# A change to a kernel

A Trainium2 kernel in Tile. Each change is traced through the code before it is run; then its result is given, and at the end why.

## The inputs

From the reference program:

~~~python
D_MODEL = 1024
BATCH = 1
SEQ = 1024
DEPTH = 2
GRID_W = 64
CTX_LEN = 256
N_MIXERS = 2
EPS = 1e-6
S5_GC = 16
S5_G = D_MODEL // S5_GC
S5_P = 64
MLA_H = 16
MLA_NOPE = 64
MLA_ROPE = 32
MLA_V = 64
MLA_QL = D_MODEL // 2
MLA_KVL = D_MODEL // 4
MLA_QK = MLA_NOPE + MLA_ROPE
ROPE_BASE = 10000.0
Q_BLOCK = 128
FFN_HIDDEN = ((8 * D_MODEL + 3 * 256 - 1) // (3 * 256)) * 256
kernel_name = 'hybrid_s5_mla_adaln_prefix_trunk'
_drawn_inputs = setup_inputs
def setup_inputs(seed: int = 0) -> dict:
    key = jax.random.key(seed)
    ks = iter(jax.random.split(key, 64))
    f32 = jnp.float32
    D = D_MODEL
    NA = (DEPTH + 1) // 2
    NB = DEPTH // 2
    def nrm(shape, scale):
        return jax.random.normal(next(ks), shape, f32) * scale
    n = jnp.arange(S5_P, dtype=f32)
    return {
        'x': nrm((BATCH, SEQ, D), 1.0),
        'c': nrm((BATCH, D), 1.0),
        'ctx': nrm((BATCH, CTX_LEN, D), 1.0),
        'c_ctx': nrm((D,), 1.0),
        'mod_w': nrm((DEPTH, D, 6 * D), 0.5 * D ** -0.5),
        'mod_b': nrm((DEPTH, 6 * D), 0.02),
        'norm_mix': 1.0 + nrm((DEPTH, D), 0.02),
        'norm_ffn': 1.0 + nrm((DEPTH, D), 0.02),
        'ffn_w_in': nrm((DEPTH, D, 2 * FFN_HIDDEN), D ** -0.5),
        'ffn_w_out': nrm((DEPTH, FFN_HIDDEN, D), FFN_HIDDEN ** -0.5),
        's5_w_in': nrm((NA, D, D), D ** -0.5),
        's5_A_re': -0.5 + nrm((NA, 2, S5_G, S5_P), 0.01),
        's5_A_im': math.pi * n + nrm((NA, 2, S5_G, S5_P), 0.01),
        's5_log_step': jax.random.uniform(next(ks), (NA, 2, S5_G), f32, math.log(1e-3), math.log(1e-1)),
        's5_B_re': nrm((NA, 2, S5_G, S5_P, S5_GC), (2 * S5_GC) ** -0.5),
        's5_B_im': nrm((NA, 2, S5_G, S5_P, S5_GC), (2 * S5_GC) ** -0.5),
        's5_C_re': nrm((NA, 2, S5_G, S5_GC, S5_P), S5_P ** -0.5),
        's5_C_im': nrm((NA, 2, S5_G, S5_GC, S5_P), S5_P ** -0.5),
        's5_D': nrm((NA, D), 1.0),
        's5_w_glu': nrm((NA, D, 2 * D), D ** -0.5),
        's5_w_out': nrm((NA, D, D), D ** -0.5),
        'mla_w_in': nrm((NB, D, MLA_QL + MLA_KVL + MLA_ROPE), D ** -0.5),
        'mla_q_a_norm': 1.0 + nrm((NB, MLA_QL), 0.02),
        'mla_kv_a_norm': 1.0 + nrm((NB, MLA_KVL), 0.02),
        'mla_w_q_b': nrm((NB, MLA_QL, MLA_H * MLA_QK), MLA_QL ** -0.5),
        'mla_w_kv_b': nrm((NB, MLA_KVL, MLA_H * (MLA_NOPE + MLA_V)), MLA_KVL ** -0.5),
        'mla_q_norm': 1.0 + nrm((NB, MLA_QK), 0.02),
        'mla_k_norm': 1.0 + nrm((NB, MLA_QK), 0.02),
        'mla_w_o': nrm((NB, MLA_H * MLA_V, D), (MLA_H * MLA_V) ** -0.5),
    }
def setup_inputs(seed=0):
    import zlib
    import numpy as np
    out = dict(_drawn_inputs(seed))
    spreads = {}
    factors = {'ctx': 7.948,
     'c_ctx': 3.31,
     'norm_mix': 8.0,
     'norm_ffn': 6.52,
     's5_A_re': 8.0,
     's5_A_im': 3.028,
     's5_log_step': 3.649,
     's5_B_re': 4.44,
     's5_B_im': 4.391,
     's5_C_re': 4.298,
     's5_C_im': 4.118,
     'mla_q_a_norm': 8.0,
     'mla_kv_a_norm': 8.0,
     'mla_w_q_b': 2.831,
     'mla_q_norm': 8.0,
     'mla_k_norm': 8.0}
    for name, (base, spread) in spreads.items():
        noise = np.random.default_rng([zlib.crc32(name.encode()), seed]).standard_normal(out[name].shape)
        drawn = base * np.exp(spread * noise) if base else spread * noise
        out[name] = __import__('jax').numpy.asarray(drawn.astype(out[name].dtype))
    for name, factor in factors.items():
        out[name] = (out[name] * factor).astype(out[name].dtype)
    return out
~~~

## The kernel

This version passes the check below. Parts that the changes do not touch are left out, as marked.

~~~python
import math
import numpy as np
import concourse.bass as bass
import concourse.tile as tile
from concourse import mybir
F32 = mybir.dt.float32
F32R = mybir.dt.float32r
I32 = mybir.dt.int32
AF = mybir.ActivationFunctionType
ALU = mybir.AluOpType
AX = mybir.AxisListType
PSUM = bass.MemoryType.PSUM
DRAM = bass.MemoryType.DRAM
D = 1024
SEQ = 1024
CTX = 256
TB = 8
JC = CTX // TB
JL = SEQ // TB
J = JC + JL
# ... lines 21 to 25 left out
C16 = 16
# ... lines 27 to 58 left out
def _constants():
# ... lines 60 to 86 left out
    sg = np.ones((128, 3), np.float32)
# ... lines 88 to 92 left out
def _prepare(inp):
# ... lines 94 to 99 left out
    cc = np.stack([a["c"][0], a["c_ctx"]])
    o["cc"] = cc
    o["cT"] = cc.reshape(2, 8, 128).transpose(2, 1, 0).reshape(128, 16)
    mw = a["mod_w"]
# ... lines 104 to 122 left out
    cr, ci = (a[n][0].transpose(3, 1, 0, 2) for n in ("s5_C_re", "s5_C_im"))
# ... lines 124 to 151 left out
def trunk(tc, I, out, dbg=None):
# ... lines 153 to 166 left out
    V, S, Q, T, D_ = (Engine(*e) for e in zip("VSQTD", (nc.vector, nc.scalar, nc.gpsimd, nc.tensor, nc.sync)))
    dma = D_.dma_start
    def mul(o, a, b, e=V):
        e.tensor_tensor(o, a, b, op=ALU.mult)
    def add(o, a, b, e=V):
# ... lines 172 to 174 left out
    def ts(o, a, s1, s2, o0, o1, e=V):
        e.tensor_scalar(o, a, s1, s2, op0=o0, op1=o1)
    def copy(o, a):
        S.activation(o, a, AF.Copy)
    def gather(o, a):
        Q.dma_start(o, a, accum_op=ALU.add)
    def split(h, l, x):
        S.activation(h, x, AF.Copy)
        V.tensor_tensor(l, x, h.bitcast(F32), op=ALU.subtract)
# ... lines 184 to 188 left out
    def pool(name, bufs=1, side="left", space=None):
        kw = {} if space is None else {"space": space}
        cm = tc.tile_pool(name=name, bufs=bufs, side=side, reuse_waits="tile", **kw)
        p = cm.__enter__()
        opened.append((p, cm))
        return p
    def close(*ps):
        for p in ps:
            i = [k for k, (q, _) in enumerate(opened) if q is p][0]
            opened.pop(i)[1].__exit__(None, None, None)
# ... lines 199 to 207 left out
    def psA(n=2):
        return pp.tile([128, 2, 512], F32, name="psA", tag="psA", bufs=n)
    def psG():
        return psA(4)
    nB = [3]
    def psB(n=None):
        return pp.tile([128, 512], F32, name="psB", tag="psB", bufs=n or nB[0])
    def wblock():
        return wp.tile([128, 2, 512], F32R, name="wb", tag="wb", bufs=6)
# ... lines 217 to 219 left out
    class Weights:
        def __init__(self, specs, ahead=4, raws=3, scratch=None, raw=None):
            self.specs, self.ahead, self.raws, self.scratch, self.raw = specs, ahead, raws, scratch, raw or wraw
# ... lines 223 to 226 left out
        def load(self):
            while len(self.loaded) < len(self.specs):
                aps, n = self.specs[len(self.loaded)]
                if self.held + len(aps) > self.raws:
# ... lines 231 to 233 left out
                for ap in aps:
                    ts_.append(self.raw(len(self.loaded)))
                    dma(ts_[-1][:, :n * 128], ap)
                self.loaded.append(ts_)
        def emit(self):
# ... lines 239 to 248 left out
            w = x.shape[-1]
            split(o[:, 0, :w], o[:, 1, :w], x)
# ... lines 251 to 254 left out
            self.ready.append(o)
        def quarters(self, s, w):
            return [t[:, k * w:k * w + w] for t in self.loaded[s] for k in range(2)]
        def combined(self, s, j, w):
            a11, a12, a21, a22 = self.quarters(s, w)
            if j == 0:
                self.s1, self.s2 = (self.scratch()[:, :w] for _ in range(2))
# ... lines 262 to 271 left out
        def take(self):
            while len(self.ready) < 1 + self.ahead and self.pos < len(self.items):
                self.emit()
            return self.ready.pop(0)
        def whole(self, n):
            return [self.take() for _ in range(-(-n // 4))]
    def weights(specs):
        ws, ns = Weights([((ap,), n) for ap, n in specs]), iter(specs)
        return lambda: ws.whole(next(ns)[1])
    def mm3(outs, w, xs, nk, ks=None):
        for k in range(nk) if ks is None else ks:
            wk = slice(k % 4 * 128, k % 4 * 128 + 128)
            for i, (wpart, part) in enumerate(((1, 0), (0, 1), (0, 0))):
                for n, o in enumerate(outs):
                    T.matmul(o, w[k // 4][:, wpart, wk], xs(k, n)[part],
                             start=(k == 0 and i == 0), stop=(k == nk - 1 and i == 2))
    deferred = []
    def const(name, w, p=cp):
        t = p.tile([128, w], F32, name=name)
        if p is cp:
            deferred.append((t, I[name]))
        else:
            dma(t, I[name])
        return t
    def load_consts():
        for t, ap in deferred:
            dma(t, ap)
        deferred.clear()
# ... lines 300 to 317 left out
    def mod_gain(l, half):
        i = (1 if half == 0 else 4) * 8
        n = 2 * l + half
        V.scalar_tensor_tensor(amul[:, n], modv[l][:, i:i + 8, :], 1.0,
                               gn[:, n * 8:n * 8 + 8, None].to_broadcast([128, 8, 2]),
                               op0=ALU.add, op1=ALU.mult)
    def mshift(l, half, ft, v):
        return modv[l][:, (0 if half == 0 else 24) + ft, v:v + 1]
    def mgate(l, half, ft, v):
        return modv[l][:, (16 if half == 0 else 40) + ft, v:v + 1]
    def single(pst):
        while True:
            t = pst()
            for n in range(t.shape[1]):
                yield t[:, n]
    def square(o, x):
        S.activation(o, x, AF.Square)
    def rstd_of(acc, dim, ncol, nsub, pst, r=None):
        w = ncol // nsub
        for n, o in zip(range(nsub), single(pst)):
            a = acc[:, n * w:n * w + w]
            T.matmul(o[:, :w], ones, a, start=True, stop=True)
            S.activation(a, o[:, :w], AF.Sqrt, bias=eps, scale=1.0 / dim)
        r = acc if r is None else r
        V.reciprocal(r, acc)
        return r
    def halves(t):
        return t.rearrange("p (n w) -> p n w", n=2)
    def psN():
        return psB(8).rearrange("p (n w) -> p n w", n=1)
    behind_of = []
    def modnorm(p, xs, ncol, nsub, ranges, l, half, put, pst, nb=3, spare=None, order=range(8)):
        acc = spare[0] if spare else p.tile([128, ncol], F32, name="acc", tag="nacc", bufs=1)
        if behind_of:
            V.tensor_copy(acc[:, 0:1], behind_of.pop())
        for f in range(8):
            if f == 0:
                square(acc, xs[0])
            else:
                sq = spare[f] if spare else p.tile([128, ncol], F32, name="sq", tag="ns", bufs=nb)
                square(sq, xs[f])
                add(acc, acc, sq, Q)
            if f % 2:
                yield
        r = rstd_of(acc, D, ncol, nsub, pst, spare and spare[1])
        yield
        for ft in order:
            t = xs[ft] if spare else p.tile([128, ncol], F32, name="nt", tag="ns", bufs=nb)
            mul(t, xs[ft], r, (V, Q)[ft // 4])
            for view, v in ranges:
                S.activation(view(t), view(t), AF.Identity, bias=mshift(l, half, ft, v),
                             scale=amul[:, 2 * l + half, ft, v:v + 1])
            put(ft, t)
            yield
    def put_split(h, new):
        def put(ft, t):
            h.append(new())
            split(h[-1][:, 0], h[-1][:, 1], t)
        return put
    def put_seven(p, h, new, w):
        first = {}
        def put(ft, t):
            if ft < 4:
                first[ft] = t
                return
            a = first.pop(ft - 4)
# ... lines 384 to 390 left out
            for k, b in ((0, halves(a)), (2, halves(t)), (4, c)):
                n = b.shape[1]
                split(o[:, k:k + n, 0], o[:, k:k + n, 1], b)
            h.append(o)
        return put
    SEVEN = (0, 2, 4, 6, 5, 1, 3)
    def step(g, n=1):
        for _ in range(n):
            if g is not None:
                next(g, None)
    def mixed(t):
        return t.rearrange("p (t j) -> p t j", j=J)
    R0 = ((lambda t: mixed(t)[:, :, 0:JC], 1), (lambda t: mixed(t)[:, :, JC:J], 0))
    RL = ((lambda t: t, 0),)
    def hl_of(tiles, w):
        return lambda k, n: (tiles[k][:, 0, n * w:n * w + w], tiles[k][:, 1, n * w:n * w + w])
    ubd = [dp.tile([TB, C16, 8, J], F32, name=f"ub{f}") for f in range(8)]
    ybd = [dp.tile([128, TOK], F32, name=f"yb{f}") for f in range(8)]
    ktd = [dp.tile([4, 32, 240], F32, name=f"kd{f}") for f in range(16)]
    xld = dp.tile([128, 8, SEQ], F32, name="xld")
    qd = dp.tile([HEADS, 2, 128, 512], F32, name="qd")
    kd = dp.tile([HEADS, 128, TOK], F32, name="kdr")
    vd = dp.tile([HEADS, 128, 10, 64], F32, name="vd")
    rkd = dp.tile([8, 2, TOK], F32, name="rkd")
# ... lines 415 to 421 stand in the diff
    f8 = sp.tile([128, GD], F32, name="f8")
    bp = [sp.tile([128, TB, GD], F32, name=n) for n in ("bpr", "bpi")]
    cpw = [sp.tile([128, TB, GD], F32, name=n) for n in ("cpr", "cpi")]
    bb1 = sp.tile([128, GD + 1, C16], F32, name="bb1")
    bb2 = sp.tile([128, GD, C16], F32, name="bb2")
    sg = const("sg", 3)
    def frac(o, y, n):
        ts(n, y, MAGIC, MAGIC, ALU.add, ALU.subtract)
        sub(o, y, n)
    def trig(c, s, f, a, scale=TWO_PI_DOWN):
        S.activation(a, f, AF.Abs)
        S.activation(s, f, AF.Sin, scale=scale)
        S.activation(c, a, AF.Sin, scale=-TWO_PI_DOWN, bias=hpi)
    def mod_first(st):
        cT = st.tile([128, 8, 2], F32, name="cT")
        dma(cT.rearrange("p a b -> p (a b)"), I["cT"])
# ... lines 438 to 457 stand in the diff
        add(modv[0][:, 0:16, :].rearrange("p (n q) v -> p q n v", q=4),
            pt.rearrange("p (q n r) -> p q n r", q=4, n=4)[:, :, :, 0:2],
            modb[:, 0:16, None].rearrange("p (n q) v -> p q n v", q=4).to_broadcast([128, 4, 4, 2]))
        mod_gain(0, 0)
    def discretise(st):
        W = GD
        def small(name, dt=F32):
            return st.tile([128, W], dt, name=name)
        are, aim, ls = small("are"), small("aim"), small("ls")
        for t, n in ((are, "are"), (aim, "aim"), (ls, "ls")):
            dma(t, I[n])
        t1, t2, t3 = small("t1"), small("t2"), small("t3")
        dt_ = small("dt")
        ni = small("ni", I32)
        def tanh_exp(o, x):
            S.activation(t1, x, AF.Tanh, scale=0.5)
            ts(t2, t1, -1.0, 1.0, ALU.mult, ALU.add)
            V.reciprocal(t2, t2)
            ts(t1, t1, 1.0, 1.0, ALU.mult, ALU.add)
            mul(o, t1, t2)
        ts(t3, ls, LOG2E, MAGIC, ALU.mult, ALU.add)
        ts(t3, t3, MAGIC, -126.0, ALU.subtract, ALU.max)
        ts(t3, t3, 127.0, 0.0, ALU.min, ALU.add)
        V.scalar_tensor_tensor(dt_, t3, -LN2_HI, ls, op0=ALU.mult, op1=ALU.add)
        V.scalar_tensor_tensor(dt_, t3, -LN2_LO, dt_, op0=ALU.mult, op1=ALU.add)
        tanh_exp(dt_, dt_)
        ts(t3, t3, 127.0, 8388608.0, ALU.add, ALU.mult)
        V.tensor_copy(ni, t3)
        mul(dt_, dt_, ni.bitcast(F32))
        la = small("la")
        S.activation(la, are, AF.Abs)
        mag = small("mag")
        V.scalar_tensor_tensor(t3, la, -1.0, dt_, op0=ALU.mult, op1=ALU.mult)
        tanh_exp(mag, t3)
        ph = small("ph")
        mul(ph, aim, dt_)
        ts(ph, ph, INV_2PI, 0.0, ALU.mult, ALU.add)
        frac(ph, ph, t1)
        cs, sn = small("cs"), small("sn")
        trig(cs, sn, ph, t1)
        pr = st.tile([128, 9, W], F32, name="pr")
        pi = st.tile([128, 9, W], F32, name="pi")
# ... lines 500 to 506 left out
        ts(t2, ph, 8.0, 0.0, ALU.mult, ALU.add)
        frac(f8, t2, t1)
        c8, s8 = small("c8"), small("s8")
        trig(c8, s8, f8, t1)
        m1 = st.tile([128, 8, W], F32, name="m1")
        m3_ = st.tile([128, 8, W], F32, name="m3")
        for a in (1, 2, 4):
            ar_ = pr[:, a:a + 1].to_broadcast([128, a, W])
            ai_ = pi[:, a:a + 1].to_broadcast([128, a, W])
# ... lines 516 to 524 left out
            return t.rearrange("p t (r d) -> p t r d", d=2)[:, :, :, d]
        c8b = c8[:, None, :].to_broadcast([128, 8, W])
        s8b = s8[:, None, :].to_broadcast([128, 8, W])
        for o, (x1, x2), op in ((bp[0], (pr, pi), ALU.add), (bp[1], (pi, pr), ALU.subtract)):
            mul(m1, x1[:, 0:8], c8b)
            mul(m3_, x2[:, 0:8], s8b)
            V.tensor_tensor(by_d(o, 0), by_d(m1, 0)[:, ::-1], by_d(m3_, 0)[:, ::-1], op=op)
            V.tensor_tensor(by_d(o, 1), by_d(m1, 1), by_d(m3_, 1), op=op)
# ... lines 533 to 539 stand in the diff
        V.reciprocal(den, den)
        ts(t1, pr[:, 1], 1.0, 0.0, ALU.subtract, ALU.add)
        mul(t2, t1, la)
        mul(cr, pi[:, 1], li)
        sub(cr, cr, t2)
        mul(cr, cr, den)
        mul(t2, pi[:, 1], la)
        mul(ci, t1, li)
# ... lines 548 to 559 stand in the diff
            cib = ci[:, g0:g0 + gh, None].to_broadcast([128, gh, C16])
            o1, o2 = bb1[:, g0:g0 + gh], bb2[:, g0:g0 + gh]
            mul(o1, b1, crb)
            mul(tb, b2, cib)
            add(o1, o1, tb)
# ... lines 565 to 586 stand in the diff
    def w_in_mod(xc, f, e):
        t = xc[:, f]
        for view, v in R0:
            a, b = amul[:, 0, f, v:v + 1], mshift(0, 0, f, v)
            if e is S:
# ... lines 592 to 654 stand in the diff
            gather(o, a)
        owed.clear()
    def stack(k, name, p_, x1, x2, e, p, nb):
        k0 = 4 * k
        def pw(t):
            return t.rearrange("p t g -> p g t")[:, k0:k0 + 4, :, None].to_broadcast(sh)
        def cf(t):
            return t[:, :, None, :].to_broadcast(sh)
        u = ge.tile(sh, F32, name="su", tag="su" + name, bufs=1 if e is Q else 2)
        a = p.tile(sh, F32, name=name, tag=name, bufs=nb)
        mul(a, pw(p_[0]), cf(x1), e)
        mul(u, pw(p_[1]), cf(x2), e)
        if e is Q:
            add(a, a, u, e)
        else:
            owed.append((a.rearrange("p g t c -> p (g t c)"), u.rearrange("p g t c -> p (g t c)")))
        return a.rearrange("p g t c -> p g (t c)")
    def stack_in(k):
        k0 = 4 * k
# ... lines 674 to 683 stand in the diff
    def turned(k):
        bs, (cs, c1) = sbs.pop(k), scs[k]
        q, half = k // 2, k % 2
        if half == 0:
            pks[q] = psB()
        pk = pks[q]
# ... lines 690 to 696 stand in the diff
        for gi in range(2):
            s = 2 * half + gi
            o = pk[32 * s:32 * s + 32]
            def b2(d):
                kk = 4 * k + 2 * gi + d
                return bb1[:, kk:kk + 2, :].rearrange("p a b -> p (a b)")
            for d, oc, c0 in ((0, 128, 0), (1, 0, 16)):
                T.matmul(o[:, oc:oc + 112], b2(d), cs[:, 2 * gi + d, c0:c0 + 112], start=True, stop=True,
                         tile_position=(0, 32 * s))
            for d in range(2):
                T.matmul(o[:, 112:128], b2(d), c1[:, 2 * gi + d, :], start=d == 0, stop=d == 1,
                         tile_position=(0, 32 * s))
        bts[k] = bt
    def lag_out(q):
        kt = gp.tile([128, 240], F32, name="kt", bufs=1)
        pk = pks.pop(q)
        copy(kt[:, :112], pk[:, :112])
        copy(kt[:, 128:240], pk[:, 128:240])
        V.scalar_tensor_tensor(kt[:, 112:128], dmask, dk[:, q:q + 1], pk[:, 112:128], op0=ALU.mult, op1=ALU.add)
        dma(ktd[q].rearrange("s c k -> (s c) k"), kt)
    def lag_in(q):
        mt = gp.tile([128, 4, 128], F32, name="mt", bufs=3)
        for t in range(TB):
            dma(mt[16 * t:16 * t + 16],
                ktd[q][:, 0:16, 16 * (7 - t):16 * (7 - t) + 128].rearrange("g c k -> c g k"))
        mts[q] = mt
    def load_u(ft):
        ug = gp.tile([128, 8, JX], F32, name="ug")
        dma(ug[:, :, :J], ubd[ft].rearrange("t c g j -> (t c) g j"))
        return ug
# ... lines 727 to 733 stand in the diff
        return t.rearrange("p g (d j) -> p g d j", d=2)[:, :, :, :J]
    def turns_in(t):
        return pairs(t)
    def turns_out(t):
        return pairs(t[:, :, :2 * JX])
    def tables_a(n):
        def flat(t):
            return t[:, :2 * sht[2]].rearrange("p (a b) -> p a b", a=2)[:, :, :2 * JX]
        ty = flat(wp.tile([128, 1024], F32, name="ty", tag="wr"))
        tn = flat(wp.tile([128, 1024], F32, name="tn", tag="wb", bufs=6))
        for i in range(4):
            l = slice((i % 2) * JX, (i % 2) * JX + JX)
            S.activation(ty[:, i // 2, l], idx[:, l], AF.Copy, scale=f8[:, 4 * n + i:4 * n + i + 1])
        S.activation(tn, ty, AF.Identity, bias=magic)
        tys[n] = ty, tn
    def tables_b(n):
        ty, tn = tys[n]
        V.scalar_tensor_tensor(ty, tn, MAGIC, ty, op0=ALU.subtract, op1=ALU.subtract)
    def tables_c(n):
        ty, tn = tys.pop(n)
        tcs = gp.tile(sht, F32, name="tcs", bufs=4)
# ... lines 755 to 795 stand in the diff
        for sw in range(2):
            v = psA()
            for i in range(4):
                d = i % 2
                T.matmul(v[:, i // 2, d * J:d * J + J], bt[:, i, 64 * sw:64 * sw + 128],
                         ug[:, (2 * n + i // 2) % 8, d:d + J], start=True, stop=True)
            va.append(v)
        return va
    def in_turn(n, va):
        pq = []
        for v, t, nm in zip(va, tab[n], ("ww", "pq")):
            p_ = gt.tile(sh4, F32, name=nm, tag=nm, bufs=NW if nm == "ww" else NPC)
            mul(p_.rearrange("p (g d) j -> p g d j", g=2),
                v[:, :, :2 * J].rearrange("p g (d j) -> p g d j", d=2), turns_in(t))
            pq.append(p_)
        owed.append(tuple(p_.rearrange("p a j -> p (a j)") for p_ in pq))
        return pq[0]
    def states(w):
        z = wp.tile([128, 1024], F32, name="zz", tag="wb", bufs=6)[:, :4 * J].rearrange("p (a b) -> p a b", a=4)
# ... lines 815 to 817 left out
    def scans(n, w, z):
        def scan(o, x_, i, init):
            m_ = o.shape[-1]
            V.tensor_tensor_scan(o, r8[:, 4 * n + i:4 * n + i + 1].to_broadcast([128, m_]), x_,
                                 init, op0=ALU.mult, op1=ALU.add)
        for i in (1, 3):
            scan(z[:, i, 0:JC - 1][:, ::-1], w[:, i, 0:JC - 1][:, ::-1], i, 0.0)
        for i in (0, 2):
            scan(z[:, i, 1:J], w[:, i, 0:J - 1], i, 0.0)
        for i in (1, 3):
            scan(z[:, i, JC:J][:, ::-1], w[:, i, JC:J][:, ::-1], i, z[:, i, 0:1])
    def turn_back(n, z):
        qc = gt.tile(sh4, F32, name="qc", bufs=2)
        qs = gt.tile(sh4, F32, name="qs", bufs=2)
# ... lines 832 to 834 left out
    def out_products(n, rot):
        cs, cw = scs.pop(n)[0], cws.pop(n)
        ug, mt = ugs[n // 4], mts[n // 2]
        py = psB()
        for gi in range(2):
            o = py[:, gi * J:gi * J + J]
            T.matmul(o, mt[:, (2 * n + gi) % 4], ug[:, (2 * n + gi) % 8, :J], start=True, stop=False)
            for d in range(2):
                for i in range(2):
                    T.matmul(o, (cs, cw)[i][:, 2 * gi + d], rot[i][:, 2 * gi + d],
                             start=False, stop=d == 1 and i == 1)
        return py
    def out_copy(n, py):
        f = n // 4
        if n % 4 == 0:
            gys[f] = gt.tile([128, 8, J], F32, name="gy", bufs=NGY)
        gl = (2 * n) % 8
        copy(gys[f][:, gl:gl + 2], py[:, :2 * J].rearrange("p (g j) -> p g j", g=2))
    def store_y(f_):
        dst = ybd[f_].rearrange("(g c) (t j) -> t c g j", g=8, t=TB)
        for t in range(TB):
            dma(dst[t], gys[f_][16 * t:16 * t + 16])
# ... lines 857 to 859 left out
    for n in range(2):
        pend[n] = states(in_turn(n, in_products(n)))
        settle()
    rot = None
    pinned.update("VSQTD")
    for n in range(NS5 + 1):
        if n % 4 == 0 and n + 4 < NS5:
            ugs[n // 4 + 1] = load_u(n // 4 + 1)
        if n % 2 == 0 and (n + AHEAD + 2) // 2 < NS5 // 2:
            load_c((n + AHEAD + 2) // 2)
        if n + 2 < NS5:
# ... lines 871 to 888 stand in the diff
        if n % 2 == 1 and (n + AHEAD + 1) // 2 < NS5 // 2:
            sign_c((n + AHEAD + 1) // 2)
        if n + 3 < NS5:
            tables_b(n + 3)
        if n + 2 < NS5:
            pend[n + 2] = states(in_turn(n + 2, va))
        if n + 4 < NS5:
            stack_in(n + 4)
        settle()
        if n + 3 < NS5 and n % 2 == 0:
            lag_out((n + 2) // 2)
        if n + 3 < NS5:
# ... lines 901 to 908 stand in the diff
            ws.load()
        if n == 31:
            ws.ahead = 0
            ws.ahead = 0
            first_w = [ws.whole(8)]
    close(gp, ge, sp)
    xp = pool("x0", 1, "right")
    x = xp.tile([128, 8, TOK], F32, name="x")
    hA = pool("hA", 8, "right")
    def tA():
# ... lines 919 to 931 stand in the diff
    s1 = pool("s1")
    s0 = pool("s0")
    sbc.append(s0.tile([128, 1024], F32, name="sbc1"))
    def mod_row(l, i, vecs=(1, 0)):
        w = wraw()
        dma(w, I["mt0"][i - 16] if l == 0 else I["mt1"][i])
        for v in vecs:
            scr = s0.tile([128, 1024], F32, name="scr", tag="scr", bufs=1) if v else w
            V.scalar_tensor_tensor(scr, w, 1.0, sbc[v], op0=ALU.mult, op1=ALU.mult,
                                   accum_out=modv[l][:, i, v:v + 1])
    todo = [(0, i) for i in range(16, 48)] + [(1, i) for i in range(16)]
    def mod_rows(n):
        for _ in range(n):
            mod_row(*todo.pop(0))
# ... lines 946 to 953 left out
    def resid0(m, pv, c0, half):
        for n in range(2):
            for v, js in ((1, slice(0, JC)), (0, slice(JC, J))):
                xv = mixed(x[:, m, c0 + n * 320:c0 + n * 320 + 320])[:, :, js]
                V.scalar_tensor_tensor(xv, mixed(pv[n])[:, :, js], mgate(0, half, m, v), xv,
                                       op0=ALU.mult, op1=ALU.add)
    def gelu_y(o, raw):
        y = s0.tile([128, 640], F32, name="gy", tag="gy", bufs=2)
        S.activation(y, raw, AF.Gelu_apprx_tanh)
        split(o[:, 0], o[:, 1], y)
        return o
    def load_gy(out_):
        for ft in range(8):
            o = tA()
            raw = o[:, 1].bitcast(F32)
            dma(raw, ybd[ft][:, 640:1280])
            out_.append(gelu_y(o, raw))
            yield
    h = []
    gyt = [gelu_y(tA(), x[:, ft, 0:640]) for ft in range(8)]
    pinned.clear()
    close(pp)
# ... lines 976 to 978 left out
    for c in range(2):
        av = []
        for m in range(8):
            pts = [psG(), psG()]
            first = c == 0 and m == 0
            wts = first_w if first else [ws.whole(8), ws.whole(8)]
            for ks in [[k] for k in range(8)] if first else [range(8)]:
                for pt, wt in zip(pts, wts):
                    mm3([pt[:, 0, :320], pt[:, 1, :320]], wt, hl_of(gyt, 320), 8, ks)
            pts = [pt[:, :, :320] for pt in pts]
            sg = s0.tile([128, 2, 320], F32, name="sg", tag="sg", bufs=2)
            S.activation(sg, pts[0], AF.Sigmoid)
            mul(sg, pts[1], sg)
            o = tB()
            split(halves(o[:, 0]), halves(o[:, 1]), sg)
            av.append(o)
            if c == 0 and m == 0:
                for v in range(2):
                    dma(sbc[v], bass.AP(tensor=I["cc"].tensor, offset=I["cc"].offset + v * 1024, ap=[[0, 128], [1, 1024]]))
                    S.activation(sbc[v], sbc[v], AF.Silu)
            if c == 1 and m in (1, 2, 3, 4, 7):
                step(bgn)
            mod_rows((0, 3, 3, 3, 3, 3, 3, 3, 3, 3, 3, 3, 3, 3, 1, 0)[8 * c + m])
            if c == 0:
                V.tensor_copy(x[:, m, 0:1], sg[:, 0, 0:1])
                dma(x[:, m], I["xT"][:, m])
# ... lines 1005 to 1008 left out
        else:
# ... lines 1010 to 1013 left out
            close(s0, hA)
            hS = pool("hS0", 4, "right")
            bg, rate = bgn, 1
        for m in range(8):
            wt = ws.whole(8)
            pt = psG()
            mm3([pt[:, 0, :320], pt[:, 1, :320]], wt, hl_of(av, 320), 8)
            step(bg, rate)
# ... lines 1022 to 1029 left out
    def ffn_weights(l, p, raws=3, raw=None, chunks=2):
        specs = []
        def hid(i):
            specs.append(([I[f"fi{l}"][m] for m in (i, NH + i)], 8))
        def proj(i0, n):
            specs.extend(((I[f"fo{l}"][m][:, i0 * 128:(i0 + n) * 128],), n) for m in range(8))
        for _ in range(chunks):
# ... lines 1037 to 1046 left out
        return Weights(specs, 4, raws, lambda: p.tile([128, 512], F32, name="ws", tag="ws", bufs=3), raw)
    def pair_of(p, ws, h, w, pst):
        banks = single(pst)
        def product(j):
            wt = ws.take()
            o = next(banks)[:, :w]
            for k in range(4):
                b = h[k][:, SEVEN[j]]
                for i, (wpart, part) in enumerate(((1, 0), (0, 1), (0, 0))):
                    T.matmul(o, wt[:, wpart, k * 128:k * 128 + 128], b[:, part],
# ... lines 1057 to 1060 left out
        sg = p.tile([128, 2, w], F32, name="sg", tag="sg", bufs=2)
        copy(u, product(0))
        add(sg[:, 0], u, product(1))
# ... lines 1064 to 1067 left out
        add(sg[:, 1], u, o5)
        add(up[:, 1], up[:, 0], o5)
        add(up[:, 0], up[:, 0], o3)
        add(sg[:, 1], sg[:, 1], product(6))
        S.activation(sg, sg, AF.Silu)
        mul(sg, sg, up)
        return sg
    def ffn(p, new, ws, l, h, nsub, w, resid_to, pst, extra=lambda i: None, bg=None):
        def hidden(i):
            sg = pair_of(p, ws, h, w * nsub // 2, pst)
            n_ = sg.shape[1]
            o = new()
            split(o[:, 0].rearrange("p (n w) -> p n w", n=n_),
                  o[:, 1].rearrange("p (n w) -> p n w", n=n_), sg)
            extra(i)
            return o
        def project(i0, tiles):
            n_ = len(tiles)
            last = i0 + n_ == NH
            for m in range(8):
                pts = [o[:, :w] for _, o in zip(range(nsub), single(pst))]
                mm3(pts, ws.whole(n_), hl_of(tiles, w), n_)
                if last:
                    step(bg)
                resid_to(m, pts, last)
# ... lines 1093 to 1095 left out
        for gsz in GROUPS[l]:
# ... lines 1097 to 1099 left out
            for i in range(1, gsz):
                tiles.append(hidden(i0 + i))
                if i0 + i >= NH - EARLY:
                    k = next(early, None)
                    if k == 0 and bg is not None:
                        behind_of.append(tiles[-1][:, 0, 0:1].bitcast(F32))
                    if k is not None:
                        step(bg)
# ... lines 1108 to 1110 left out
        step(bg, 13)
    h1, h2, h3 = [], [], []
    def extra0(i):
        mod_row(1, 16 + i, (0,))
    def extra1(i):
        if i < 10:
            mod_row(1, 38 + i, (0,))
        if i == 10:
            add(modv[1][:, 16:48, 0], modv[1][:, 16:48, 0], modb[:, 64:96])
            V.scalar_tensor_tensor(amul[:, 3, :, 0], modv[1][:, 32:40, 0], 1.0, gn[:, 24:32],
                                   op0=ALU.add, op1=ALU.mult)
    def resid_ffn0(c):
        def f(m, pv, last):
            resid0(m, pv, c * 640, 1)
            if last and c == 1:
                dma(xld[:, m].rearrange("p (t j) -> p t j", t=TB), mixed(x[:, m])[:, :, JC:J])
        return f
    close(s1, hB)
# ... lines 1129 to 1131 left out
    def tA2():
        if not hA:
            close(hS)
            hA.append(pool("hA2", 8, "right"))
# ... lines 1136 to 1146 left out
    sc = pool("sc")
# ... lines 1148 to 1157 left out
    def low_tiles(c):
        ckn.append(qa[c].tile([128, 2, 2, 640], F32R, name="ckn"))
        qan.append([qa[c].tile([128, 2, 512], F32R, name=f"qan{k}") for k in range(4)])
# ... lines 1161 to 1163 left out
    NS = 2
# ... lines 1165 to 1176 left out
    def part(c, h, bg, late):
        tk = m1.tile([128, 640], F32, name="tk", bufs=1)
        dma(tk, I["tk"][:, c * 640:c * 640 + 640])
        acc, raws = None, []
        for m in (4, 5, 6, 0, 1, 2, 3):
# ... lines 1182 to 1194 left out
            if m == 6:
                sq = m1.tile([128, 640], F32, name="sq", tag="ns", bufs=NS)
# ... lines 1197 to 1209 left out
            else:
# ... lines 1211 to 1215 left out
                if m in (4, 0):
                    acc = qa[0].tile([128, 640], F32, name="acc", tag="lacc", bufs=1)[:, :ncol]
                    square(acc, raw)
                else:
                    sq = m1.tile([128, 640], F32, name="sq", tag="ns", bufs=NS)[:, :ncol]
                    square(sq, raw)
                    add(acc, acc, sq, Q)
            if m == 6:
                raws = []
# ... lines 1225 to 1259 left out
    def squares(pt, w, e):
        sq = mp.tile([128, 640], F32, name="sq", bufs=2)[:, :w]
# ... lines 1262 to 1266 left out
    def queries_out(hd, wt, first, last):
        pt = psA(3)
# ... lines 1269 to 1273 left out
        def small():
            if first:
                qacc[:] = [pp.tile([128, 512], F32, name="qacc", tag="qacc", bufs=1)]
            for n in range(2):
                for i in range(2):
                    T.matmul(qacc[0][0:32], selr[:, 31 - hd - 16 * n:63 - hd - 16 * n], sqs[n][:, i],
                             start=first and n == 0 and i == 0, stop=last and n == 1 and i == 1)
        later(small)
    def keys_in(hp_, wt):
# ... lines 1283 to 1291 left out
        def small():
            pk = psB(1)
            kraw[hp_].append(pk)
            for k in range(4):
                for i in range(2):
                    T.matmul(pk[:, :320], selr[:, 128 - 32 * k:256 - 32 * k],
                             sqs[k // 2][:, i, k % 2 * 320:k % 2 * 320 + 320],
                             start=(k, i) == (0, 0), stop=(k, i) == (3, 1))
        later(small)
    def values_out(hg, wt):
        vt = big().rearrange("p (h a d) -> p h a d", h=4, a=10)
        for i in range(0, 10, 4):
            pt = psA(3)
            ns = range(min(4, 10 - i))
# ... lines 1306 to 1330 left out
    def keys_spread(hp_):
# ... lines 1332 to 1334 left out
        bt = big()
# ... lines 1336 to 1338 left out
    def keys_out(hp_):
        raw, bt = kraw.pop(hp_)
# ... lines 1341 to 1351 left out
        pt = psB(1)
# ... lines 1353 to 1366 left out
    next_w = weights([(I[wsrc[a][0]][i], wsrc[a][1]) for a, i in seq])
# ... lines 1368 to 1394 left out
    at = pool("at")
# ... lines 1396 to 1409 left out
    def split_v(hd):
        _, vt, vr = kv[hd]
# ... lines 1412 to 1422 left out
    def scores_a(n, b):
        hd, hf = units[n]
        kt, qt = kv[hd][0], qts[n]
        pa = pp.tile([128, 2, 512], F32, name="psS", tag="psS", bufs=2)
# ... lines 1427 to 1434 left out
    def scores_b():
# ... lines 1436 to 1439 left out
        pb = pp.tile([128, 256], F32, name="psE", tag="psE", bufs=1)
# ... lines 1441 to 1445 left out
        sc = scq[:, i, hd:hd + 1]
# ... lines 1447 to 1471 left out
        pt = pp.tile([128, 512], F32, name="psT", tag="psT", bufs=2)
# ... lines 1473 to 1484 left out
        for part in range(2):
# ... lines 1486 to 1570 left out
    next_w = weights([(I["wo"][m], 8) for m in range(8)] * 2)
# ... lines 1572 to 1576 left out
    h, h1, ot1 = [], [], []
# ... lines 1578 to 1597 left out
def kernel(**inputs):
# ... lines 1599 to 1603 left out
    I = {n[3:]: nc.dram_tensor(n, v.shape, mybir.dt.from_np(v.dtype), kind="ExternalInput").ap()
# ... lines 1605 to 1612 left out
~~~

## The check

Each version is built for the chip and then run in the instruction-level simulator with its race detector on. The run must end, and the outputs must be finite and agree with the reference within bounds. A version can fail by a data race, a semaphore race, a deadlock, NaN or inf, wrong values, a read of memory that it has not written, or a refusal by the build. The simulator fills memory that was never written with NaN and refuses most reads of bytes that still belong to an earlier tile. Tile gives a tile its slot at its first write; tiles of one tag take their slots in the order in which the code first writes them, while other ready work may be reordered; a deadlock over slots is found when the kernel is built.

## Change 1, to the kernel above

~~~diff
--- before.py
+++ after.py
@@ -415,7 +415,7 @@
     rsd = dp.tile([HEADS, SEQ], F32, name="rsd")
     od = dp.tile([HEADS, 2, 128, 512], F32, name="od")
     pp = pool("ps0", 4, space=PSUM)
-    sl = pool("s5l")
+    hq = pool("s5q", 8)
     sp = pool("s5p", 1, "right")
     GD = 2 * G
     r8 = pp.tile([128, GD], F32, name="r8", tag="r8", bufs=1)
@@ -438,20 +438,17 @@
         S.activation(cT, cT, AF.Silu)
         m2 = st.tile([128, 512], F32, name="m2")
         Q.memset(m2, 0.0)
-        pa = [psA() for _ in range(2)]
-        pts = [pa[n // 2][:, n % 2] for n in range(4)]
+        pts = psB()
         for k in range(8):
             mw = st.tile([128, 2048], F32, name="mw", bufs=4)
             dma(mw, I["mw0"][k])
             for n in range(4):
-                T.matmul(pts[n][32 * n:32 * n + 2, :], cT[:, k, :], mw[:, n * 512:n * 512 + 512],
+                T.matmul(pts[32 * n:32 * n + 2, :], cT[:, k, :], mw[:, n * 512:n * 512 + 512],
                          start=k == 0, stop=k == 7, tile_position=(0, 32 * n))
-            if k == 0:
-                step(g, 2)
             if k == 3:
                 load_consts()
         for n in range(4):
-            copy(m2[32 * n:32 * n + 2], pts[n][32 * n:32 * n + 2, :])
+            copy(m2[32 * n:32 * n + 2], pts[32 * n:32 * n + 2, :])
         pt = psB()
         for i in range(4):
             T.transpose(pt[:, i * 128:i * 128 + 128], m2[:, i * 128:i * 128 + 128], ident)
@@ -533,7 +530,8 @@
         for o, x, k in zip(cpw, (pr, pi), (1.0, -1.0)):
             S.activation(by_d(o, 0), by_d(x, 0)[:, 1:9], AF.Copy, scale=k)
             ts(by_d(o, 1), by_d(x, 1)[:, 8:0:-1], k, 0.0, ALU.mult, ALU.add)
-        den, cr, ci, li = small("den"), small("cr"), small("ci"), aim
+        den, li = small("den"), aim
+        cr, ci = (sp.tile([128, W], F32, name=n) for n in ("cr", "ci"))
         mul(den, la, la)
         mul(t1, li, li)
         add(den, den, t1)
@@ -548,12 +546,15 @@
         V.scalar_tensor_tensor(ci, t2, -1.0, ci, op0=ALU.mult, op1=ALU.subtract)
         mul(ci, ci, den)
         ts(ci, ci, sg[:, 0:1], 0.0, ALU.mult, ALU.add)
+        ts(bp[1], bp[1], sg[:, 0:1], 0.0, ALU.mult, ALU.add)
+        return cr, ci
+    def coefficients(cr, ci):
         Q.memset(bb1[:, GD], 0.0)
         gh = GD // 4
+        def part():
+            return hq.tile([128, 640], F32, name="hq", tag="hq")[:, :gh * C16].rearrange("p (a b) -> p a b", b=C16)
         for g0 in range(0, GD, gh):
-            b1 = st.tile([128, gh, C16], F32, name="b1")
-            b2 = st.tile([128, gh, C16], F32, name="b2")
-            tb = st.tile([128, gh, C16], F32, name="tb")
+            b1, b2, tb = part(), part(), part()
             dma(b1.rearrange("p a b -> p (a b)"), I["b1"][:, g0 * C16:(g0 + gh) * C16])
             dma(b2.rearrange("p a b -> p (a b)"), I["b2"][:, g0 * C16:(g0 + gh) * C16])
             crb = cr[:, g0:g0 + gh, None].to_broadcast([128, gh, C16])
@@ -565,22 +566,23 @@
             mul(o2, b2, crb)
             mul(tb, b1, cib)
             sub(o2, o2, tb)
-        ts(bp[1], bp[1], sg[:, 0:1], 0.0, ALU.mult, ALU.add)
-    hp = pool("s5h", 8)
-    def load_x(p, c):
-        x = p.tile([128, 8, 640], F32, name="xc", bufs=1)
+            yield
+    N0, N1 = 6 * J, 2 * J
+    def load_x(p, c0, w, tag):
+        x = p.tile([128, 8, w], F32, name=tag, tag=tag, bufs=1)
         for f in range(0, 8, 2):
-            dma(x[:, f:f + 2], I["xT"][:, f:f + 2, c * 640:c * 640 + 640])
+            dma(x[:, f:f + 2], I["xT"][:, f:f + 2, c0:c0 + w])
         return x
     def w_in_norm(p, xc):
-        acc = p.tile([128, 640], F32, name="acc", tag="nacc", bufs=1)
+        w = xc.shape[-1]
+        acc = p.tile([128, 640], F32, name="acc", tag="nacc", bufs=1)[:, :w]
         square(acc, xc[:, 0])
         for f in range(1, 8):
-            sq = p.tile([128, 640], F32, name="sq", tag="ns", bufs=3)
+            sq = p.tile([128, 640], F32, name="sq", tag="ns", bufs=2)[:, :w]
             square(sq, xc[:, f])
             add(acc, acc, sq, (V, Q)[f % 2])
         yield
-        r = rstd_of(acc, D, 640, 2, psA)
+        r = rstd_of(acc, D, w, w // 320, psA)
         for f in range(8):
             mul(xc[:, f], xc[:, f], r, (V, Q)[f % 2])
         yield
@@ -592,63 +594,57 @@
                 S.activation(view(t), view(t), AF.Identity, bias=b, scale=a)
             else:
                 ts(view(t), view(t), a, b, ALU.mult, ALU.add)
-    def w_in_split(xc, f):
-        o = hp.tile([128, 2, 640], F32R, name="h")
-        split(o[:, 0], o[:, 1], xc[:, f])
-        return o
-    def w_in_mm(c, h, beside):
-        for m in range(8):
-            w = next_w()
-            pt = psA()
-            mm3([pt[:, 0, :320], pt[:, 1, :320]], w, hl_of(h, 320), 8)
-            ut = hp.tile([128, 640], F32, name="ut", bufs=2)
-            copy(ut.rearrange("p (n w) -> p n w", n=2), pt[:, :, :320])
-            for t in range(4):
-                dma(ubd[m][4 * c + t].rearrange("c g j -> g c j"), ut[:, t * J:t * J + J])
-            beside(m)
     next_w = weights([(I["swi"][m], 8) for m in range(8)] * 2)
-    st = pool("st")
-    x = load_x(st, 0)
+    def w_in_out(m, ut, t0):
+        for t in range(ut.shape[-1] // J):
+            dma(ubd[m][t0 + t].rearrange("c g j -> g c j"), ut[:, t * J:t * J + J])
+    def w_in_first(m):
+        pt, pb = psA(), psB()
+        mm3([pt[:, 0, :320], pt[:, 1, :320], pb[:, :320]], next_w(), hl_of(h0, 320), 8)
+        ut = hp.tile([128, N0], F32, name="ut", bufs=1)
+        copy(halves(ut[:, :640]), pt[:, :, :320])
+        copy(ut[:, 640:], pb[:, :320])
+        w_in_out(m, ut, 0)
+    def w_in_last(m, w):
+        pb = psB()
+        mm3([pb[:, :320]], w, hl_of(h1, 320), 8)
+        ut = hq.tile([128, N1], F32, name="u1", bufs=1)
+        copy(ut, pb[:, :320])
+        w_in_out(m, ut, 6)
+    st = pool("st", 1, "right")
+    sd = pool("sd")
+    sa = pool("sa")
+    x = load_x(st, 0, 640, "xc")
     dma(*deferred.pop(0))
-    sa = pool("sa")
-    g = w_in_norm(st, x)
+    factors = discretise(sd)
+    for _ in w_in_norm(st, x):
+        pass
     mod_first(sa)
-    close(sa)
-    h = []
-    for f in range(8):
-        w_in_mod(x, f, (V, V, S)[f % 3])
-        h.append(w_in_split(x, f))
-    close(st)
-    st = pool("st")
-    x = load_x(st, 1)
-    g = w_in_norm(st, x)
-    def beside(m):
-        step(g if m in (0, 3) else None)
-        if m == 4:
-            for f in range(8):
-                w_in_mod(x, f, S)
-    w_in_mm(0, h, beside)
-    h = [w_in_split(x, f) for f in range(8)]
-    sa = pool("sa")
-    discretise(sa)
-    close(sa)
-    close(st)
+    xb = load_x(st, 640, 320, "xb")
+    for _ in w_in_norm(st, xb):
+        pass
+    close(sa, sd)
+    hp = pool("s5h", 8)
+    h0 = [hp.tile([128, 2, N0], F32R, name="h") for _ in range(8)]
+    for xc, c0 in ((x, 0), (xb, 640)):
+        for f in range(8):
+            w_in_mod(xc, f, (V, V, S)[f % 3])
+            o = h0[f][:, :, c0:c0 + xc.shape[-1]]
+            split(o[:, 0], o[:, 1], xc[:, f])
     JX = J + 1
     idx = const("idx", 2 * JX, sp)
     dmask = const("dmask", C16, sp)
     dk = const("dk", 16, sp)
-    ge = pool("ge", 1, "right")
-    gp = pool("gs", 2, "right")
     coef, sbs, scs, cws, bts, pks, mts = {}, {}, {}, {}, {}, {}, {}
     def load_c(q):
-        c = ge.tile([128, 2, 8, C16], F32, name="cc", bufs=6)
+        c = ge.tile([128, 2, 8, C16], F32, name="cc", bufs=4)
         dma(c.rearrange("p a b c -> p a (b c)"), I["c12"][q])
         coef[q] = c
     def sign_c(q):
         c = coef[q]
         S.activation(c[:, 0], c[:, 0], AF.Copy, scale=sg[:, 1:2])
     sh = [128, 4, TB, C16]
-    AHEAD = 6
+    AHEAD = 4
     owed = []
     def settle():
         for o, a in owed:
@@ -674,10 +670,10 @@
         sbs[k] = stack(k, "sb", bp, bb1[:, k0:k0 + 4], bb2[:, k0:k0 + 4], Q, ge, 2)
     def stack_out(k):
         c = coef[k // 2][:, :, 4 * (k % 2):4 * (k % 2) + 4]
-        scs[k] = stack(k, "sc", cpw, c[:, 0], c[:, 1], V, gp, 8), c[:, 0]
+        scs[k] = stack(k, "sc", cpw, c[:, 0], c[:, 1], V, ge, 6), c[:, 0]
     def swap(k):
         cs = scs[k][0]
-        cw = gp.tile([128, 4, 128], F32, name="cw", bufs=4)
+        cw = gp.tile([128, 4, 128], F32, name="cw", bufs=3)
         dma(cw[0:64], cs[64:128])
         dma(cw[64:128], cs[0:64])
         cws[k] = cw
@@ -690,7 +686,7 @@
         pt = psB()
         for s in range(4):
             T.transpose(pt[:, s * 128:s * 128 + 128], bs[:, s], ident)
-        bt = gp.tile([128, 4, 192], F32, name="bt", bufs=3)
+        bt = gp.tile([128, 4, 192], F32, name="bt", bufs=2)
         ptv = pt.rearrange("p (a b) -> p a b", a=4)
         copy(bt[:, :, 0:128], ptv)
         copy(bt[:, :, 128:192], ptv[:, :, 0:64])
@@ -727,7 +723,7 @@
     def pad_u(ft):
         copy(ugs[ft][:, :, J:JX], ugs[ft][:, :, 0:1])
     ugs, gys, tab, tys = {}, {}, {}, {}
-    NPC, NW, NGY = 2, 3, 2
+    NPC, NW, NGY = 2, 3, 1
     sh4 = [128, 4, J]
     sht = [128, 2, 2 * JX + 2]
     def pairs(t):
@@ -755,41 +751,54 @@
         tsn = gp.tile(sht, F32, name="tsn", bufs=4)
         trig(tcs[:, :, :2 * JX], tsn[:, :, :2 * JX], ty, tn, sg[:, 2:3])
         tab[n] = tcs, tsn
-    def beside(m):
-        if m == 1:
+    g = coefficients(*factors)
+    for m in range(8):
+        w_in_first(m)
+        if m < 4:
+            step(g)
+        if m == 0:
+            x = load_x(st, N0, N1, "xc1")
+            g1 = w_in_norm(st, x)
+        if m in (1, 2):
+            step(g1)
+        if m == 3:
+            h1 = []
+            for f in range(8):
+                w_in_mod(x, f, S)
+                h1.append(hq.tile([128, 2, N1], F32R, name="hq", tag="hq"))
+                split(h1[f][:, 0], h1[f][:, 1], x[:, f])
+            close(st)
+            ge = pool("ge", 1, "right")
             for q in range(AHEAD // 2 + 1):
                 load_c(q)
                 sign_c(q)
-        if m == 4:
-            for k in range(2):
-                stack_in(k)
-                stack_out(k)
-                settle()
-                turned(k)
+        if m >= 5:
+            stack_in(m - 5)
+            stack_out(m - 5)
+            settle()
+    close(hp)
+    gp = pool("gs", 2, "right")
+    gt = pool("gr", 2)
+    w_in_last(0, next_w())
+    ugs[0] = load_u(0)
+    for k in range(3):
+        turned(k)
+        if k == 0:
+            stack_out(3)
+            settle()
+        if k < 2:
+            swap(k)
+        if k == 1:
             lag_out(0)
             lag_in(0)
-            swap(0)
-        if m == 6:
-            for k in range(2, 4):
-                stack_in(k)
-                stack_out(k)
-                settle()
-            turned(2)
-            for k in range(1, 2):
-                swap(k)
-        if m == 3:
-            ugs[0] = load_u(0)
-        if 5 <= m:
-            tables_a(m - 5)
-            tables_b(m - 5)
-            tables_c(m - 5)
-        if m == 7:
-            for k in range(4, AHEAD):
-                stack_out(k)
-                settle()
-    w_in_mm(1, h, beside)
-    close(hp)
-    gt = pool("gr", 2)
+    for n in range(3):
+        tables_a(n)
+        tables_b(n)
+        tables_c(n)
+    stack_in(3)
+    settle()
+    for m in range(1, 4):
+        w_in_last(m, next_w())
     def in_products(n):
         bt, ug = bts.pop(n), ugs[n // 4]
         va = []
@@ -871,18 +880,24 @@
             swap(n + 2)
         if n % 2 == 1 and (n + 1) // 2 < NS5 // 2:
             lag_in((n + 1) // 2)
+        if n < 4:
+            w = next_w()
         if n < NS5:
             scans(n, *pend[n])
         if n + 3 < NS5:
             tables_a(n + 3)
         if n > 0:
             out_copy(n - 1, out_products(n - 1, rot))
+            if n % 4 == 0:
+                store_y(n // 4 - 1)
         if n + 2 < NS5:
             va = in_products(n + 2)
         if n < NS5:
             rot = turn_back(n, pend.pop(n)[1])
         if n + 3 < NS5:
             turned(n + 3)
+        if n < 4:
+            w_in_last(n + 4, w)
         if n + AHEAD < NS5:
             stack_out(n + AHEAD)
         settle()
@@ -901,8 +916,6 @@
             tables_c(n + 3)
         if n % 4 == 1 and n + 3 < NS5:
             pad_u(n // 4 + 1)
-        if n % 4 == 1 and n > 1:
-            store_y(n // 4 - 1)
         if n == 28:
             ws = Weights([((I[a][i],), 8) for _ in range(2) for a, i in
                           [("swg", i) for m in range(8) for i in (8 + m, m)] + [("swo", m) for m in range(8)]], 4, 2)
@@ -919,13 +932,11 @@
         return hA.tile([128, 2, 640], F32R, name="ha", tag="ha")
     def raw_y(ft):
         dma(x[:, ft, 0:640], ybd[ft][:, 0:640])
-    for ft in range(7):
+    for ft in range(8):
         raw_y(ft)
-    store_y(7)
-    raw_y(7)
     first_w.append(ws.whole(8))
     ws.ahead = 4
-    close(gt, sl)
+    close(gt, hq)
     sb = pool("sb")
     sbc = [sb.tile([128, 1024], F32, name="sbc")]
     hB = pool("hB", 8)
~~~

### Trace

1. The diff in order.
 - Left pool `sl` becomes `hq` with 8 bufs.
 - `mod_first` puts four column groups in one `psB` bank, and `step(g, 2)` goes.
 - `cr` and `ci` move to `sp`; `coefficients` becomes a generator on `hq` tiles.
 - `load_x` and `w_in_norm` take widths. The w_in product is cut into `N0` = 960 and `N1` = 320 columns, through `w_in_first` and `w_in_last`.
 - `discretise(sd)` now precedes `mod_first(sa)`.
 - Buffer counts: `cc` 6 to 4, `sc` 8 to 6 (now in `ge`), `cw` 4 to 3, `bt` 3 to 2, `NGY` 1, `AHEAD` 4.
 - A prelude runs `w_in_last(0..3)`. The pinned loop runs `w_in_last(n + 4, w)` for n < 4, with `w = next_w()` ahead of the scans.
 - `store_y` moves up.

2. `mod_first`: do four accumulation groups in one bank clear each other? Group n writes partitions 32n and 32n+1. The Trainium skill's PSUM page clears written-bits per bank and 32-partition quadrant, so `start=k == 0` of group n touches only its own quadrant. Closed.

3. `coefficients`: `gh` = 128/4 = 32, so a part is 512 of 640 columns. There are 12 parts over 8 slots, and each is dead after its trip. Then eight `h1` tiles of 2·320 columns take the same 2560 bytes. `w_in_first(0..3)` is followed by four steps, so `bb1` and `bb2` are full before `stack_in(0)` at m = 5. Closed.

4. `ubd`: `w_in_first` writes t = 0..5 and `w_in_last` writes t = 6, 7. `load_u(0)` follows `w_in_last(0)`. `load_u(1)` at n = 0 follows `w_in_last(1)`. `load_u(4)` is issued at n = 12, after `w_in_last(4)` at n = 0. Tile orders these DRAM accesses. Closed.

5. `bt` has 2 slots but `turned(0..2)` makes three. The third copy waits for the matmuls of `in_products(0)`, which need only `bt` 0, `ug` 0 and `psA`. This part precedes `pinned.update`, so other ready work may go ahead. Closed. `cw` with 3: `swap(n + 2)` waits for `out_products(n - 1)`, whose `mt` and `ug` were issued earlier on the sync queue. Closed.

6. `sg`: is it loaded before `discretise`? `const("sg", 3)` uses `cp`, so it only joins `deferred`. `dma(*deferred.pop(0))` loads the first entry alone, and `load_consts()` runs at k = 3 of `mod_first`, now after `discretise`, which reads `sg[:, 0:1]`. If any constant was deferred before `sg`, this is a read ahead of its write. The left-out lines after `load_consts` decide which entry is first; the early pop served the norm, which does not read `sg`. The suspicion stands strongly, as a fault that would show when run.

7. Tag `wb` has 6 slots, shared by weight blocks, `tn` and `zz`. `weights` uses ahead = 4, and `whole(8)` makes two takes. Each take emits until 5 are ready, then pops one. After 12 calls to `next_w` (8 in `w_in_first`, 4 in `w_in_last`), 24 blocks are taken and 28 emitted, so 25..28 are live. `states` creates z0 and z1. The scans leave column 0 of rows 0 and 2, and column JC-1 of rows 1 and 3, unwritten; the left-out lines of `states` presumably fill them, which would make z0 and z1 live at once. Count: 4 + 2 = 6, full at the loop's start.

8. Trip n = 0. `next_w` pops 25 and 26 and emits 29 and 30. `split` of 29 on the scalar engine waits for a slot. The tensor engine goes on: `in_products(2)` has both `psA` tiles free after `in_turn(1)`. `turned(3)` needs a `psB` for `pt`, and `w_in_last(4)` one for `pb`. `psB` holds pk1, pt and pb, exactly 3. So `w_in_last(4)` runs, frees 25 and 26, and 29 and 30 get slots. Then `tn` 3 takes z0's slot after `turn_back(0)`, and z2 takes the slot of `tn` 3 after `tables_c(3)`. This trip completes.

9. Trip n = 1. `wb` holds z1, z2, 27, 28, 29 and 30, which is 6. `next_w` pops 27 and 28 and emits 31 and 32. The `S.activation(h, x, AF.Copy)` of 31 waits for a release. Candidates: z1, freed by `turn_back(1)` behind the vector subtraction of that same split and behind `scans(1)`; or 27/28, freed by `w_in_last(5)`.

10. Can the tensor engine reach `w_in_last(5)`? In order it runs `out_products(0)` with `py` in `psB`, `in_products(3)`, then `turned(4)`. For k = 4, `half == 0`, so a new `pks[2]` is taken, plus `pt`. pk1 left in `lag_out(1)` at n = 0. The three `psB` slots are now py, pk2 and pt. `pb = psB()` in `w_in_last(5)` is a fourth. py is released by `out_copy(0)`, pt by the copies into `bt`, both scalar-engine work coded after the split of 31; pk2 is released by `lag_out(2)` in trip 2.

11. The cycle: the split of 31 waits for a `wb` slot, which waits for `w_in_last(5)`, which waits for a `psB` slot, which waits for `out_copy(0)`, behind the split on the scalar queue. If `zz` were instead first written by the scans, 31 and 32 would fit, but z1 and then `tn` 4 would wait for 27/28, and `tn` 4 again stands before `out_copy(0)`. Both readings close the ring. The escape is reordering on the scalar engine, and `pinned.update("VSQTD")` just before the loop names that engine. The body of `Engine` is left out; its name and place point to program order.

12. `scs` with 6 slots: after `out_products(n - 1)`, n..n+4 are live, 5 tiles. `gys` with 1: `store_y` follows the last copy of the old tile and precedes the next group's first copy. Closed. The space sum lacks `cp` and `wp` lines and cannot be formed.

13. Weighing: the slot ring over `wb` and `psB` at n = 1 would be found while the kernel is built, before any instruction reads `sg`. The early read of `sg` ranks second because it would appear only at run time. Both rest partly on left-out lines. The forecast is a deadlock over slots, with the unwritten read as the alternative.

Verdict before the run: it deadlocks (chance of passing: 17 in 100).

### Result

The version deadlocked.

~~~text
DeadlockException: Deadlock detected!
Tile wb_1846 (needed by I-1847, InstActivation from kernel.py::162) is waiting for a slot of tag 'wb' (without tag= or offset=, a tile's tag is its name) of pool 'w' (bufs=6); all of that tag's slots are held by wb_1648, wb_1651, wb_1727, wb_1730, zz_1716, zz_1815.
Tile psB_1909 (needed by I-1910, InstMatmult from kernel.py::162) is waiting for a slot of tag 'psB' (without tag= or offset=, a tile's tag is its name) of pool 'ps0' (bufs=3); all of that tag's slots are held by psB_1865, psB_1892, psB_1893.
If the tiles on a line above must be live at the same time, raise bufs= for their tag or give some of them another tag.
  line 1618, in kernel: with _tile.TileContext(nc) as tc:
~~~

## Trying a fix

Steps 9 to 11 found it: wb_1846 is block 31; psB_1909 is `pb` of `w_in_last(5)`, behind psB_1865, psB_1892 and psB_1893. A repair must run that product before `py` and `turned(4)` fill `psB`. Step 6's likely unloaded `sg` is mended too.

~~~diff
--- before.py
+++ after.py
@@ -617,4 +617,5 @@
     x = load_x(st, 0, 640, "xc")
     dma(*deferred.pop(0))
+    load_consts()
     factors = discretise(sd)
     for _ in w_in_norm(st, x):
@@ -882,5 +883,5 @@
             lag_in((n + 1) // 2)
         if n < 4:
-            w = next_w()
+            w_in_last(n + 4, next_w())
         if n < NS5:
             scans(n, *pend[n])
@@ -897,6 +898,4 @@
         if n + 3 < NS5:
             turned(n + 3)
-        if n < 4:
-            w_in_last(n + 4, w)
         if n + AHEAD < NS5:
             stack_out(n + AHEAD)
~~~

At trip 1 the product takes a `psB` slot left free by trip 0 and releases blocks 27 and 28, so 31 and 32 fit. `pb` is copied out before the scalar engine meets `tn`, which takes the slot of z1 after `turn_back(1)`. Only 32 blocks exist, so trips 2 and 3 emit none. `load_consts()` now precedes every read of `sg`. What remains is a hidden later ring, a space total or an undisclosed value fault. Chance of passing: 72 in 100.

The patched version passed the check.

The pass confirms that running `w_in_last(n + 4, next_w())` ahead of `out_products` cures the ring in the build; the patched version was not run on a chip. The try said that a repair must run the product earlier, which is too strong: the message also names more slots or another tag, and no run tried either. The patch gives up the product's later place, beside `turned(n + 3)`, and keeps the rest of the change. No run tested the `load_consts()` hunk alone. That `sg` was unloaded is a guess at left-out lines, which the try called likely.

## Why change 1 failed

The rule comes from the message: a tile waits until a slot of its tag is free. The ring closes when the work that would free the slot is itself queued behind the waiting write, or waits for work that is. In the passing kernel `w_in_mm(1, h, beside)` was coded in full before the first `states`, so its blocks were not held against the scan loop's `zz` tiles.

On a chip. The build stops while the instructions are being ordered, so no program exists and nothing reaches a chip.

The trace in hindsight. Steps 9 to 11 decided it: the six `wb` holders, the three `psB` holders and the trip are those that the message lists, so far as its id order shows.

Steps 7 and 11 rested on left-out lines of `states` and of `Engine`. The held `zz_1716` and `zz_1815` show that `zz` has its slot before its scans, so the alternative reading in step 11 falls away. The stop itself fits the order on the pinned engines that step 11 took.

Step 6, the read of `sg` in `discretise` ahead of `load_consts()`, was not settled. It depends on which constant is deferred first, in left-out lines, and the build stopped before any instruction ran. The patched version does not have that read: `load_consts()` stands before `factors = discretise(sd)`.

To carry over. When weight products are moved into a loop whose other tiles share the weights' tag, count blocks taken ahead plus the loop's live tiles against `bufs`. Then check whether the matmul that frees a block needs a PSUM slot whose release is coded behind the next block's write on an engine that keeps program order.
